# A change to a kernel

A Trainium2 kernel in raw Bass. Each change is traced through the code before it is run; then its result is given, and at the end why.

## The inputs

From the reference program:

~~~python
D_MODEL = 1024
BATCH = 1
SEQ = 1024
DEPTH = 2
DEC_BATCH = 1
DEC_SEQ = 64
PAST_LEN = 512
CHUNK = 64
HEAD_DIM = 64
N_EVEN = (DEPTH + 1) // 2
N_ODD = DEPTH // 2
EPS = 1e-6
ROPE_THETA = 10000.0
A_HEADS = 8
A_KV_HEADS = 2
IDX_HEADS = 8
IDX_DIM = 64
IDX_W_SCALE = (IDX_HEADS * IDX_DIM) ** -0.5
TOPK_MAX = 256
QBLOCK = 128
B_HEADS = 8
B_LEFT_CHUNKS = 8
B_WINDOW = B_LEFT_CHUNKS * CHUNK
B_MAX_REL = 128
C_HEADS = 16
C_KV_HEADS = 2
C_WINDOW = 128
C_LEFT_CHUNKS = C_WINDOW // CHUNK
D_FF = -(-8 * D_MODEL // (3 * 256)) * 256
EVEN_SIZES = (A_HEADS * HEAD_DIM, A_KV_HEADS * HEAD_DIM, A_KV_HEADS * HEAD_DIM,
              IDX_HEADS * IDX_DIM, IDX_DIM, IDX_HEADS,
              B_HEADS * HEAD_DIM, B_HEADS * HEAD_DIM, B_HEADS * HEAD_DIM)
EVEN_IN = (A_HEADS + 2 * A_KV_HEADS + 3 * B_HEADS) * HEAD_DIM + (IDX_HEADS + 1) * IDX_DIM + IDX_HEADS
EVEN_OUT = (A_HEADS + B_HEADS) * HEAD_DIM
ODD_IN = (C_HEADS + 2 * C_KV_HEADS) * HEAD_DIM
~~~

The reference program's inputs, by name, type and shape:

~~~text
x_prompt: float32 [1, 1024, 1024]
x_sample: float32 [1, 64, 1024]
cache_a_k: float32 [1, 1, 512, 2, 64]
cache_a_v: float32 [1, 1, 512, 2, 64]
cache_a_kidx: float32 [1, 1, 512, 64]
cache_b_k: float32 [1, 1, 512, 8, 64]
cache_b_v: float32 [1, 1, 512, 8, 64]
cache_c_k: float32 [1, 1, 128, 2, 64]
cache_c_v: float32 [1, 1, 128, 2, 64]
norm_mix: float32 [2, 1024]
norm_ffn: float32 [2, 1024]
w_in_even: float32 [1, 1024, 2888]
w_out_even: float32 [1, 1024, 1024]
a_q_norm: float32 [1, 64]
a_k_norm: float32 [1, 64]
idx_k_norm: float32 [1, 64]
b_q_norm: float32 [1, 64]
b_k_norm: float32 [1, 64]
b_rel_bias: float32 [1, 8, 257]
w_in_odd: float32 [1, 1024, 1280]
w_out_odd: float32 [1, 1024, 1024]
c_q_norm: float32 [1, 64]
c_k_norm: float32 [1, 64]
c_sinks: float32 [1, 16]
w_ffn_in: float32 [2, 1024, 5632]
w_ffn_out: float32 [2, 2816, 1024]
~~~

## The kernel

This version passes the check below. Parts that the changes do not touch are left out, as marked.

~~~python
from contextlib import ExitStack
import concourse.bass as bass
import numpy as np
from concourse import mybir
F32 = mybir.dt.float32
F32R = mybir.dt.float32r
BF16 = mybir.dt.bfloat16
I32 = mybir.dt.int32
ALU = mybir.AluOpType
ACT = mybir.ActivationFunctionType
AX = mybir.AxisListType
P = 128
D = 1024
KT = D // P
CHUNK = 64
HD = 64
SAMPLE, PROMPT, PAST = 64, 1024, 512
NTOK = SAMPLE + PROMPT
TILES = 1 + PROMPT // P
# ... lines 20 to 23 left out
TOPK_P, TOPK_S = 256, 144
MASKED = -1e30
SW = 512
IDX_SCALE = 512 ** -0.5
EVEN_GROUPS = [("ikv", 328, 3, 3), ("iq", 512, 0, 8), ("aq", 512, 8, 8),
               ("bq", 512, 8, 0), ("bk", 512, 8, 0), ("bv", 512, 0, 0)]
ODD_GROUPS = [("ckv", 256, 2, 2), ("cq0", 512, 8, 8), ("cq1", 512, 8, 8)]
def tile_cols(t):
    return (0, P) if t == 0 else (SAMPLE + P * (t - 1), SAMPLE + P * t)
def cuts_for(col_end):
    return 1 + max(i for i, (c0, _) in enumerate(CUTS) if c0 < col_end)
TOPK_TILES = [0] + list(range(3, TILES))
def score_width(t):
    return PAST + SAMPLE if t == 0 else P * t
PIECES = []
# ... lines 39 to 46 stand in the diff
_o = 0
for _t in TOPK_TILES:
    SCORE_OFF[_t] = _o
# ... lines 50 to 76 stand in the diff
        self.heads = 16 if kind == "C" else 8
        self.group = 4 if kind == "C" else 2
        self.steps = self.heads // self.group
        self.og_steps = 2 if kind == "C" else 4
        if kind == "A":
            self.blocks = list(range(8, 13)) if t == 0 else list(range(t))
        elif kind == "B":
            self.blocks = list(range(8, 13)) if t == 0 else list(range(max(0, t - 5), t))
        else:
            self.blocks = [8, 9] if t == 0 else list(range(max(0, t - 2), t))
        self.width = P * len(self.blocks) - (P - SAMPLE if t == 0 else 0)
# ... lines 88 to 93 left out
class Plan:
# ... lines 95 to 98 left out
        self.first = [sum(x.steps for x in jobs[:j]) for j in range(len(jobs) + 1)]
# ... lines 100 to 125 left out
    def bank_uses(self, j, what):
# ... lines 127 to 129 left out
        return [(what, j, i) for i in range(2 if job.kind == "C" else 1)]
    def last_step(self, g):
        j, i = self.groups[g]
        return self.first[j] + (i + 1) * self.jobs[j].og_steps - 1
    def groups_of(self, j):
        return sum(1 for x in self.groups if x[0] <= j)
    def probs_moved(self, n, x):
        return self.pt_base[n] + 1 + max(k for k, g in enumerate(self.pt_groups[n]) if any(u[0] == x for u in g))
    def count(self, kinds, use):
        return sum(1 for u in self.uses[:self.use_no[use] + 1] if u[0] in kinds)
# ... lines 140 to 156 stand in the diff
            done += 1
        out.append(done)
    return out
def spread_over_steps(done):
    free, start = [], {}
    for s, (j, i) in enumerate(EVEN_PLAN.steps):
        job = EVEN_PLAN.jobs[j]
        if job.kind == "A" and i == 0:
            start[job.t] = s
        free.append(max(680 * len(job.blocks), 2500) - 2.2 * job.width - 500)
    last = min(start[t] for t in TOPK_GROUPS[-1]) - 1
    todo = sum(item_cost(k) for k in range(done, len(ITEMS)))
    ratio, credit, out = todo / sum(free[:last]), 0, []
# ... lines 170 to 176 stand in the diff
    return out
UNIT_SHARE = 0.90
ITEMS_BY_UNIT = spread_over_units()
ITEMS_BY_STEP = spread_over_steps(ITEMS_BY_UNIT[-1])
def band_block(b):
    return (b - 8 if b >= 8 else 5 + b) % 6
def build(nc, a):
    ctx = ExitStack()
    with ctx:
# ... lines 186 to 191 left out
            def cut(self, name, shape, dt=F32):
                size = (int(np.prod(shape[1:])) * 4 + 31) // 32 * 32
                for s in self.spans:
                    if s[1] - s[0] >= size:
                        t = nc.alloc_sbuf_tensor_at(name, shape, dt, offset=s[0])
                        s[0] += size
                        return t
                raise ValueError(f"no room for {name}: {size} in {self.spans}")
        whole = Region((base, top))
# ... lines 201 to 217 left out
        neg_max = whole.cut("neg_max", [P, 6, 4])
        row_sum = whole.cut("row_sum", [P, 2, 16])
        row_inv = whole.cut("row_inv", [P, 8])
        raw_max = whole.cut("raw_max", [P, 6, 4])
        sink_e = whole.cut("sink_e", [P, 2, 16])
        cut_var = whole.cut("cut_var", [P, 3])
        cut_rstd = whole.cut("cut_rstd", [P, 3])
        tok_var = whole.cut("tok_var", [P, TILES])
        tok_rstd = whole.cut("tok_rstd", [P, TILES])
# ... lines 227 to 234 stand in the diff
        raw_at = whole.spans[0][0]
        raw = whole.cut("raw", [P, 4, SW])
        ring_hi_at = whole.spans[0][0]
        ring_hi = whole.cut("ring_hi", [P, RING, SW], F32R)
        ring_lo_at = whole.spans[0][0]
        ring_lo = whole.cut("ring_lo", [P, RING, SW], F32R)
        rest_at = whole.spans[0][0]
        xt_at = (top - KT * NTOK * 4) // 64 * 64
        xT = nc.alloc_sbuf_tensor_at("xT", [P, KT, NTOK], F32, offset=xt_at)
# ... lines 244 to 267 left out
        pr = Region((rest_at, xt_at))
        p_sq = pr.cut("p_sq", [P, 512])
        p_yn = pr.cut("p_yn", [P, 2, 512])
        p_rot = pr.cut("p_rot", [P, 512])
        p_out = pr.cut("p_out", [P, 3, 512])
# ... lines 273 to 278 stand in the diff
        hi_4, hi_8, hi_16 = [ring_hi_at + x * slot for x in (4, 8, 16)]
        lo_4, lo_8 = [ring_lo_at + x * slot for x in (4, 8)]
        idx_at = rest_at + 7 * 512 * 4
        count_flags, mask_flags, mask_cum = [], [], []
        for n, (at, at_2) in enumerate(((rest_at + 2048, rest_at + 6144), (raw_at, raw_at + 4096))):
            count_flags.append(nc.alloc_sbuf_tensor_at(f"count_flags{n}", [P, 2, 1024], BF16, offset=at))
            mask_cum.append(nc.alloc_sbuf_tensor_at(f"mask_cum{n}", [P, 1024], F32, offset=at))
            mask_flags.append(nc.alloc_sbuf_tensor_at(f"mask_flags{n}", [P, 1024], BF16, offset=at_2))
# ... lines 287 to 299 left out
        bias = [(behind_all if h < 7 else stream).cut(f"bias{h}", [P, 640]) for h in range(8)]
# ... lines 301 to 312 left out
        def bank(i):
            return s_banks[i // 2][:, 512 * (i % 2):512 * (i % 2) + 512] if i < 4 else banks[i - 4][:, :]
        def sem(name):
            return ctx.enter_context(nc.semaphore(name))
# ... lines 317 to 324 left out
        hi_done = sem("hi_done")
        lo_done = sem("lo_done")
# ... lines 327 to 349 left out
        ixt_mm = sem("ixt_mm")
        ixt_out = sem("ixt_out")
        piece_mm = sem("piece_mm")
        piece_relu = sem("piece_relu")
        piece_w = sem("piece_w")
# ... lines 355 to 360 stand in the diff
        silu_made = sem("silu_made")
        h_made = sem("h_made")
        h_hi_made = sem("h_hi_made")
        h_lo_made = sem("h_lo_made")
        dn_mm = sem("dn_mm")
# ... lines 366 to 400 left out
        EVEN0, OUT0, ODD0, OUT1 = 0, 6, 8, 11
        half_of = [0, 1, 0, 1, 0, 1, 0, 1, 0, 1, 0, 1, 0]
        half_of[OUT1], half_of[OUT1 + 1] = 0, 1
        FFN_SLICES = FGROUPS * 12
        first_slice = [8 * g + (FFN_SLICES if g >= ODD0 else 0) for g in range(len(groups))]
# ... lines 406 to 408 left out
        def wait_group(eng, g):
            if g < OUT0:
                eng.wait_ge(unit_mm, TILES * (g + 1))
            elif ODD0 <= g < OUT1:
                eng.wait_ge(unit_mm, TILES * (OUT0 + g - ODD0 + 1))
            else:
                layer = int(g >= OUT1)
                eng.wait_ge(out_mm, 24 * layer + (24 if g in (OUT0, OUT1) else 20))
        def group_free(eng, g):
            before = [x for x in range(g) if half_of[x] == half_of[g]]
            if before:
                wait_group(eng, before[-1])
# ... lines 421 to 429 left out
        def load_slice(eng, i, src, width):
            if i >= 4:
                eng.wait_ge(lo_done, i - 3)
            eng.dma_start(raw[:, i % 4, 0:width], src).then_inc(raw_in[i % 4], 16)
        def split_hi(eng, i, sl, width):
            eng.wait_ge(raw_in[i % 4], 16 * (i // 4 + 1))
            eng.activation(ring_hi[:, sl, 0:width], raw[:, i % 4, 0:width], ACT.Copy).then_inc(hi_done, 1)
        def split_lo(eng, i, sl, width):
            eng.wait_ge(hi_done, i + 1)
            eng.tensor_tensor(ring_lo[:, sl, 0:width], raw[:, i % 4, 0:width],
                              ring_hi[:, sl, 0:width].bitcast(F32), ALU.subtract).then_inc(lo_done, 1)
        def group_slices(fn, eng, g, ks):
            for k in ks:
                src, width = groups[g][k]
# ... lines 444 to 454 left out
        def stores(layer, u):
# ... lines 456 to 459 left out
            if name == "ikv":
                out.append((scr["akv"][t], (64, 320), slice(0, P)))
                pre, at = ("s", slice(0, 64)) if t == 0 else ("p", slice(r0, r0 + P))
# ... lines 463 to 465 left out
            elif name in ("aq", "bq", "bk", "bv"):
                out.append((scr[name][t], (0, 512), slice(0, P)))
                if name in ("bk", "bv") and (t == 0 or t >= 5):
                    at = slice(0, 64) if t == 0 else slice(r0 - 512, r0 - 512 + P)
# ... lines 470 to 537 left out
        def load_job(eng, layer, j):
# ... lines 539 to 543 left out
            if job.kind == "B" and job.t >= 2:
                done = job_of(plan.jobs, "B", job.t - 2)
# ... lines 546 to 548 left out
        def load_ffn(eng, layer):
            w1, w2 = a["w_up"][layer], a["w_down"][layer]
            first = ffn_slice[layer]
# ... lines 552 to 569 left out
        def _(sp):
# ... lines 571 to 592 left out
            wait_group(sp, OUT0 - 1)
# ... lines 594 to 598 left out
            for h in range(8):
                sp.dma_start(bias[h][:], a["bias"][:, h, :]).then_inc(bias_in, 16)
            for j in range(2, len(EVEN_JOBS)):
                load_job(sp, 0, j)
            sp.wait_ge(topk_step, len(ITEMS))
# ... lines 604 to 644 left out
        def pe_norm_spread(pe, n, c):
            pe.wait_ge(diag_made, 3 * (n // 2) + c + 1)
            pe.matmul(bank(5 + c)[:, 0:384], ones[:], n_diag[:], start=True, stop=True).then_inc(rstd_spread, 1)
# ... lines 648 to 653 left out
        def pe_index_transpose(pe, u):
# ... lines 655 to 666 left out
            else:
                for i in range(4):
                    mm = pe.transpose(bank(3)[:, P * i:P * i + P], p_out[:, v % 3, P * i:P * i + P], ident[:])
            mm.then_inc(ixt_mm, 1)
        def ixt_no(v):
            return sum(1 for x in range(v) if UNITS[0][x][0] == 0 or UNITS[0][x][1] in TOPK_TILES)
        def ik_pair(v):
            return p_out[:, v % 3, 384:512]
        def pe_piece(pe, i):
            t, h, c, w, _ = PIECES[i]
            if i == 0:
# ... lines 678 to 688 stand in the diff
                width = (EVEN_GROUPS, ODD_GROUPS)[layer][g][1]
                c0, c1 = tile_cols(t)
                uu = UBASE[layer] + u
                if uu >= 3:
                    pe.wait_ge(unit_read, uu - 2)
                if layer and u < 3:
                    pe.wait_ge(dn_add, 24 * FGROUPS - 3 + u)
                out = bank(uu % 3)[:, 0:width]
                for k in range(KT):
                    if g == 0:
                        wait_xn(pe, n_norm, 8 * (cuts_for(c1) - 1) + k)
                    if t == 0:
                        pe.wait_ge(lo_done, first_slice[g0 + g] + k + 1)
# ... lines 702 to 758 left out
        def pe_attention(pe, layer):
            plan, s, b_ = plans[layer], asem[layer], (eb, cb)[layer]
            n_steps = len(plan.steps)
            def transposes(use):
                what, j, i = use
                job, n = plan.jobs[j], plan.use_no[use]
                if n:
                    before = plan.uses[n - 1]
                    if before[0] == "o":
                        pe.wait_ge(s.o_scaled, plan.count("o", before))
                    else:
                        pe.wait_ge(s.qk_out, plan.count("qk", before))
                if what == "o":
                    pe.wait_ge(s.inv_wide, plan.count("o", use))
# ... lines 773 to 849 left out
        def pe_out_project(pe, layer, g0, n_norm):
            plan, s = plans[layer], asem[layer]
            pe.wait_ge(s.o_lo, len(plan.groups))
            for v in range(24):
# ... lines 854 to 857 left out
                for k in range(KT):
                    if v in (0, 4):
                        pe.wait_ge(lo_done, first_slice[g0 + m // 4] + k + 1)
                    sl, col = 8 * half_of[g0 + m // 4] + k, P * (m % 4)
# ... lines 862 to 870 left out
        def pe_ffn(pe, layer, n_norm):
            first = ffn_slice[layer]
            ub, db = 6 * FGROUPS * layer, 24 * FGROUPS * layer
            def up(par, n, i, peeled):
                for f in range(2):
                    for c, (c0, w) in enumerate(CUTS):
# ... lines 877 to 881 left out
                        for part in range(2):
                            out = bank(2 * (q % 2) + part)[:, 0:w]
                            for k in range(KT):
                                if peeled and f == 0 and part == 0:
                                    wait_xn(pe, n_norm, 8 * c + k)
                                if q == 0 and part == 0:
                                    pe.wait_ge(lo_done, i + (k + 1))
                                col, sl = 256 * part + P * f, 8 * peeled + k
# ... lines 890 to 896 left out
            def down(par, n, i, d, last):
                pe.wait_ge(h_lo_made, n)
                for v in range(24):
# ... lines 900 to 903 left out
                    for f in range(2):
                        if m in (0, 4) and c == 0:
                            pe.wait_ge(lo_done, i + (2 * f + m // 4 + 1))
                        sl = 8 + 2 * f + m // 4
                        col = P * (m % 4)
# ... lines 909 to 928 left out
        TOK_MADE = 4
        def norm_square(eng, n, q):
# ... lines 931 to 936 left out
            if n == 0:
                eng.tensor_tensor(n_sq[:, q % 2, 0:w], x, x, ALU.mult).then_inc(sq_made, 1)
# ... lines 939 to 958 left out
        def act_gained_hi(act, n, q):
            c, k = divmod(q, KT)
            c0, w = CUTS[c]
            if n and q % 2 == 0:
                if q >= 4:
                    wait_xn(act, n, q - 4)
                act.activation(n_y[:, q // 2 % 2, 0:w], xT[:, k, c0:c0 + w], ACT.Copy, scale=norm_gain[:, n, k:k + 1])
            act.activation(act_hi[:, k, c0:c0 + w], xT[:, k, c0:c0 + w], ACT.Copy,
                           scale=norm_gain[:, n, k:k + 1]).then_inc(xn_hi, 1)
        def act_store(act, layer, v):
            if 0 <= v < len(UNITS[layer]):
# ... lines 970 to 975 stand in the diff
                name, width, nh, nr, _ = spec(layer, u)
                uu = UBASE[layer] + u
                act_store(act, layer, u - 2)
                if nh:
                    act.wait_ge(unit_mm, uu + 1)
# ... lines 981 to 983 left out
                    sq = act.activation(p_sq[:, 0:64 * nh], bank(uu % 3)[:, 0:64 * nh], ACT.Square)
                    if copied((name,)):
# ... lines 986 to 992 left out
                        sq = act.activation(p_out[:, u % 3, c0:c0 + 128], bank(uu % 3)[:, c0:c0 + 128], ACT.Copy,
                                            scale=tok_rstd[:, t:t + 1])
                        if name == "ikv":
                            sq = act.activation(idx_w[:, t, :], bank(uu % 3)[:, 320:328], ACT.Copy,
                                                scale=tok_idx[:, t:t + 1])
                    sq.then_inc(unit_sq, 1)
# ... lines 999 to 1004 stand in the diff
                        gg, tt = UNITS[0][v]
                        if gg == 0:
                            dst = ikT[:, 1536:1600] if tt == 0 else ikT[:, P * (tt - 1):P * tt]
                            src = bank(3)[:, 0:SAMPLE if tt == 0 else P]
                        else:
                            dst, src = iqT[:, TOPK_TILES.index(tt), :, :].rearrange("p a b -> p (a b)"), bank(3)
                        act.activation(dst, src, ACT.Copy).then_inc(ixt_out, 1)
                    for i in range(pieces_by(u - 1), pieces_by(u)):
                        tt, h, c, w, _ = PIECES[i]
# ... lines 1014 to 1020 stand in the diff
                        o = SCORE_OFF[tt] + c
# ... lines 1022 to 1027 stand in the diff
            plan, s, b_ = plans[layer], asem[layer], (eb, cb)[layer]
            n_steps = len(plan.steps)
            def bank7(use):
                what, j, i = use
                job, n = plan.jobs[j], plan.use_no[use]
                act.wait_ge(s.tr_mm, n + 1)
                if what == "q":
                    if j >= 2:
                        act.wait_ge(s.qk_mm, plan.first[j - 1])
                    act.activation(b_["qT"][:, j % 2, 512 * i:512 * i + 512], bank(7), ACT.Copy).then_inc(s.qk_out, 1)
                    return
                cols = SAMPLE if job.t == 0 else P
                if job.kind == "B":
                    if job.t >= 2:
                        act.wait_ge(s.qk_mm, plan.first[job_of(plan.jobs, "B", job.t - 2) + 1])
# ... lines 1043 to 1050 left out
            def copy_out(g):
# ... lines 1052 to 1054 left out
                act.activation(b_["y"][:, :], bank(6), ACT.Copy).then_inc(s.o_copy, 1)
# ... lines 1056 to 1065 left out
            def exps(n):
# ... lines 1067 to 1070 left out
                if job.kind == "C":
                    act.wait_ge(s.mx, 2 * n + 2)
                    for x in range(4):
                        L = b_["L"][n % 3][:, 256 * x:256 * x + w]
                        at = 4 * i + 2 * (x % 2) + x // 2
                        act.activation(L, L, ACT.Exp, bias=neg_max[:, n % 6, x:x + 1], scale=HD ** -0.5,
                                       accum_out=row_sum[:, j % 2, at:at + 1])
# ... lines 1078 to 1081 left out
                for x in range(2):
                    act.wait_ge(s.logit, 2 * n + x + 1)
                    L = b_["L"][(2 * n + x) % 3][:, 0:w]
                    act.activation(L, L, ACT.Exp, bias=neg_max[:, n % 6, x:x + 1], scale=-1.0,
                                   accum_out=row_sum[:, j % 2, 2 * i + x:2 * i + x + 1]).then_inc(s.prob, 1)
            def probs_out(m):
                job = plan.jobs[plan.steps[m][0]]
                for x, group in enumerate(plan.pt_groups[m]):
# ... lines 1090 to 1096 left out
                    act.activation(b_["PT"][:, c:c + w], bank(4 + no % 2)[:, 0:w], ACT.Copy).then_inc(s.pt_out, 1)
            for use in plan.early[-1]:
                bank7(use)
            for n in range(n_steps + plan.tail):
                for use in plan.early[n]:
                    bank7(use)
                if n and plan.late[n - 1]:
                    out_hi(plan.group_no[plan.late[n - 1][0][1:]])
                if 0 <= n - plan.tr_lag < n_steps:
                    probs_out(n - plan.tr_lag)
# ... lines 1107 to 1113 stand in the diff
            group_slices(split_hi, act, g0, range(4, KT))
            group_slices(split_hi, act, g0 + 1, range(KT))
            def up_slices(v):
                if v >= 20:
                    if v == 20:
                        wait_group(act, g0 + 1)
# ... lines 1120 to 1125 left out
        def act_ffn(act, layer):
            ub, db = 6 * FGROUPS * layer, 24 * FGROUPS * layer
            def pieces(par, n, fresh=False, between=lambda q: None):
                for q in range(6):
# ... lines 1130 to 1134 left out
                    act.activation(silu_out[:, q % 2, 0:w], bank(2 * (q % 2))[:, 0:w], ACT.Silu).then_inc(silu_made, 1)
# ... lines 1136 to 1141 left out
            wait_group(act, (OUT0, OUT1)[layer])
# ... lines 1143 to 1160 left out
        def _(act):
# ... lines 1162 to 1166 left out
                    act_gained_hi(act, 0, 8 * c + k)
                    if c == 0 and k % 2 == 0:
                        load_x(act, 1 + k // 4, 4 * (k // 2 % 2))
                    if c == 0:
                        group_slices(split_hi, act, 0, [k])
            act_project(act, 0, EVEN0)
            group_slices(split_hi, act, OUT0, range(4))
            act.wait_ge(piece_add, len(PIECES))
            act_attention(act, 0)
            act_out_project(act, 0, OUT0, 1)
            act_ffn(act, 0)
            act_project(act, 1, ODD0)
            group_slices(split_hi, act, OUT1, range(4))
            act_attention(act, 1)
            act_out_project(act, 1, OUT1, 3)
            act_ffn(act, 1)
        def pool_project(pool, layer, g0):
            n_groups = len((EVEN_GROUPS, ODD_GROUPS)[layer])
            def tables(u):
                name, width, nh, nr, t = spec(layer, u)
# ... lines 1187 to 1198 left out
                for dst, src, gn in ((cos_g, cos, gains), (sin_g, sin, gains_sw)):
                    ins = pool.tensor_tensor(
# ... lines 1201 to 1203 left out
                ins.then_inc(unit_tab, 1)
            def token_rstd(c):
                ts, done = slice(3 * c, 3 * c + 3), TOK_MADE * (3 * layer + c)
                pool.wait_ge(tok_mean, 3 * layer + c + 1)
                pool.tensor_tensor(tok_rstd[:, ts], tok_var[:, ts], neg_half[:, 0:3], ALU.pow).then_inc(tok_made, 1)
                pool.wait_ge(tok_made, done + 1)
                pool.tensor_tensor(tok_r2[:, ts], tok_rstd[:, ts], tok_rstd[:, ts], ALU.mult).then_inc(tok_made, 1)
                pool.wait_ge(tok_made, done + 2)
                pool.tensor_scalar(tok_r2[:, ts], tok_r2[:, ts], 1.0 / HD, None, ALU.mult).then_inc(tok_made, 1)
                pool.tensor_scalar(tok_idx[:, ts], tok_rstd[:, ts], IDX_SCALE, None, ALU.mult).then_inc(tok_made, 1)
                pool.wait_ge(tok_made, done + TOK_MADE)
            def rstd(u):
                name, width, nh, nr, t = spec(layer, u)
# ... lines 1217 to 1224 left out
                pool.tensor_scalar(hr, head_ss[:, b, 0:nh], tok_r2[:, t:t + 1], EPS,
                                   ALU.mult, ALU.add).then_inc(unit_rstd, 1)
# ... lines 1227 to 1229 left out
                pool.tensor_scalar(hr, hr, tok_rstd[:, t:t + 1], None, ALU.mult).then_inc(unit_rstd, 1)
            tables(0)
            for u, (g, t) in enumerate(UNITS[layer]):
# ... lines 1233 to 1239 left out
                if layer == 0:
                    for i in range(pieces_by(u - 1), pieces_by(u)):
# ... lines 1242 to 1246 left out
                        if h:
                            pool.tensor_tensor(score[:, o:o + w], score[:, o:o + w], relu_w[:, i % 2, 0:w],
                                               ALU.add).then_inc(piece_add, 1)
                        else:
                            if tt and c + w == score_width(tt):
                                sc = score[:, o + w - P:o + w]
                                ins = pool.tensor_tensor(sc, sc, band_mask[:, 512:640], ALU.add)
                            else:
                                ins = pool.engine_nop()
                            ins.then_inc(piece_add, 1)
# ... lines 1257 to 1327 left out
        def dve_norm_acc(dve, n, c, k):
# ... lines 1329 to 1331 left out
            done = 7 * (3 * n + c) + k - 1
# ... lines 1333 to 1335 left out
            if k == 1:
                if n % 2 and c:
                    dve.wait_ge(sq_summed, 3 * (n // 2) + c)
                first = n_sq[:, (q - 1) % 2, 0:w]
            else:
                dve.wait_ge(sq_acc, done)
                first = acc
            dve.tensor_tensor(acc, first, n_sq[:, q % 2, 0:w], ALU.add).then_inc(sq_acc, 1)
        def dve_norm_rstd(dve, n, c):
            no = 3 * (n // 2) + c + 1
            dve.wait_ge(sq_summed, no)
            dve.tensor_scalar(cut_var[:], bank(5 + c)[:, 384:387], 1.0 / D, EPS, ALU.mult, ALU.add).then_inc(var_made, 1)
            dve.wait_ge(rstd_made, no)
            dve.tensor_tensor(n_diag[:].rearrange("p (i t) -> p i t", i=3),
                              ident[:].rearrange("p (o t) -> p o t", o=1).to_broadcast([P, 3, P]),
                              cut_rstd[:].rearrange("p (i o) -> p i o", o=1).to_broadcast([P, 3, P]),
                              ALU.mult).then_inc(diag_made, 1)
        def dve_norm_y(dve, n, q):
# ... lines 1354 to 1359 left out
            dve.scalar_tensor_tensor(n_y[:, q % 2, 0:w], xT[:, k, c0:c0 + w], norm_gain[:, n, k:k + 1],
                                     bank(5 + c)[:, 0:w], ALU.mult, ALU.mult).then_inc(y_made, 1)
# ... lines 1362 to 1383 left out
        def dve_token_mean(dve, layer, c):
            ts = slice(3 * c, 3 * c + 3)
            dve.wait_ge(tok_sum, 3 * layer + c + 1)
            dve.tensor_scalar(tok_var[:, ts], bank(5 + c)[:, ts], 1.0 / D, EPS, ALU.mult, ALU.add).then_inc(tok_mean, 1)
        def topk_item(dve, k, phase):
            what, g, t, bit = ITEMS[k]
            tiles = TOPK_GROUPS[g]
            g0 = TOPK_TILES.index(tiles[0])
            gs = slice(g0, g0 + len(tiles))
# ... lines 1393 to 1429 stand in the diff
                ins = dve.tensor_scalar(flags, sc, kth_t, None, ALU.is_equal)
            elif what == "scan":
                ins = dve.tensor_tensor_scan(cum, flags, flags, 0.0, ALU.add, ALU.bypass)
            elif what == "first":
                ins = dve.scalar_tensor_tensor(flags, cum, topk_left[:, c:c + 1], flags, ALU.is_le, ALU.mult)
            elif what == "select":
                ins = dve.scalar_tensor_tensor(flags, sc, kth_t, flags, ALU.is_gt, ALU.add)
            else:
                ins = dve.tensor_scalar(sc, flags, -1.0, -MASKED, ALU.add, ALU.mult)
            ins.then_inc(topk_step, 1)
        def dve_project(dve, layer):
            n_units = len(UNITS[layer])
            def sums(u):
                name, width, nh, nr, t = spec(layer, u)
                if nh:
                    n = count_units(normed, layer, u)
                    dve.wait_ge(unit_sq, n)
                    dve.tensor_reduce(head_ss[:, n % 2, 0:nh], p_sq[:, 0:64 * nh].rearrange("p (h d) -> p h d", h=nh),
                                      AX.X, ALU.add).then_inc(unit_ss, 1)
            def finish(u):
                name, width, nh, nr, t = spec(layer, u)
# ... lines 1451 to 1462 left out
                if nh:
# ... lines 1464 to 1467 left out
                    dve.tensor_tensor(heads(yn), heads(ps[:, 0:cols]), r, ALU.mult).then_inc(unit_read, 1)
                elif nr:
                    dve.tensor_scalar(yn, ps[:, 0:cols], tok_rstd[:, t:t + 1], None, ALU.mult).then_inc(unit_read, 1)
                else:
                    dve.tensor_scalar(out, ps[:, 0:cols], tok_rstd[:, t:t + 1], None, ALU.mult).then_inc(unit_read, 1)
# ... lines 1473 to 1476 left out
                if not nr:
                    g = gains[gain_of(name)][:, 0:64].rearrange("p (o d) -> p o d", o=1).to_broadcast([P, hn, HD])
                    dve.tensor_tensor(heads(out), heads(yn), g, ALU.mult).then_inc(unit_out, 1)
# ... lines 1480 to 1489 left out
                dve.tensor_tensor(r2[:, :, 0:32], y2[:, :, 32:64], s_[:, :, 0:32], ALU.mult).then_inc(unit_rot, 1)
                dve.tensor_tensor(r2[:, :, 32:64], y2[:, :, 0:32], s_[:, :, 32:64], ALU.mult).then_inc(unit_rot, 1)
                dve.wait_ge(unit_rot, 2 * n)
                ins = dve.tensor_tensor(out, out, p_rot[:, 0:cols], ALU.add)
                if name == "ikv":
                    ins.then_inc(unit_rot2, 1)
                    dve.wait_ge(unit_rot2, u + 1)
                    dve.tensor_copy(p_out[:, u % 3, 384:448], p_out[:, u % 3, 0:64])
                    ins = dve.tensor_copy(p_out[:, u % 3, 448:512], p_out[:, u % 3, 0:64])
                ins.then_inc(unit_out, 1)
            for u in range(n_units):
# ... lines 1501 to 1503 left out
                if u:
                    if layer == 0 and ITEMS_BY_UNIT[u - 1]:
                        dve.wait_ge(topk_step, ITEMS_BY_UNIT[u - 1])
# ... lines 1507 to 1517 left out
        def dve_attention(dve, layer):
# ... lines 1519 to 1536 left out
            def mask_logits(n):
# ... lines 1538 to 1541 left out
                if job.kind == "C":
                    if n >= 3:
                        dve.wait_ge(s.pt_mm, plan.pt_base[n - 2])
                    L = b_["L"][n % 3][:, :].rearrange("p (h x) -> p h x", h=4)[:, :, 0:w]
# ... lines 1546 to 1557 left out
                for x in range(2):
                    head = 2 * i + x
                    if job.kind == "B":
# ... lines 1561 to 1566 left out
                        add = bias[head][:, first_col:first_col + w]
                    elif job.t in (1, 2):
                        add = band_mask[:, first_col:first_col + w]
                    else:
                        if head == 0:
                            dve.wait_ge(topk_step, MASK_DONE[job.t])
                        add = score[:, SCORE_OFF[job.t]:SCORE_OFF[job.t] + w]
# ... lines 1574 to 1589 left out
            for i in range(3):
                if layer == 0:
                    ins = dve.memset(b_["L"][i][:, 512 + SAMPLE:640], 0.0)
# ... lines 1593 to 1717 left out
    row, col = np.arange(P)[:, None] // CHUNK, np.arange(640)[None, :] // CHUNK
    d["band_mask"] = np.where((col >= row) & (col <= 8 + row), 0.0, MASKED).astype(f)
    col = np.arange(256)[None, :] // CHUNK
# ... lines 1721 to 1772 left out
~~~

## The check

Each version is built for the chip and then run in the instruction-level simulator with its race detector on. The run must end, and the outputs must be finite and agree with the reference within bounds. A version can fail by a data race, a semaphore race, a deadlock, NaN or inf, wrong values, a read of memory that it has not written, or a refusal by the build. The simulator fills memory that was never written with NaN and refuses most reads of bytes that still belong to an earlier tile. The race detector takes semaphore waits and drains, with what follows from them, as order. Queue order serves between TensorE's matmuls and transposes, except in the row-tile case below; on another engine it does not order a compute instruction's write after an earlier compute instruction's read, whatever the distance. It also counts as data races, when nothing orders them, two engines on one PSUM bank and 32-partition quadrant, reads included; two matmuls from different row tiles of one tiling mode into one bank and quadrant; and two Pool instructions in which different Q7 cores both read or both write the same 16 partitions, the cores being counted from each operand's start partition. A wait on an engine's compute instruction covers its earlier compute instructions. Most reads of SBUF or PSUM bytes last written under another tensor's name are refused, padding included.

## Change 1, to the kernel above

~~~diff
--- before.py
+++ after.py
@@ -39,8 +39,8 @@
 for _t in TOPK_TILES:
     _n = score_width(_t)
     _parts = [(0, _n)] if _n <= 512 else [(0, _n // 2), (_n // 2, _n // 2)]
-    for _h in range(8):
-        for _i, (_c, _w) in enumerate(_parts):
+    for _i, (_c, _w) in enumerate(_parts):
+        for _h in range(8):
             PIECES.append((_t, _h, _c, _w, _h == 7 and _i == len(_parts) - 1))
 PIECE_END = {p[0]: i + 1 for i, p in enumerate(PIECES)}
 SCORE_OFF = {}
@@ -50,27 +50,35 @@
     _o += score_width(_t)
 SCORE_COLS = _o
 TOPK_GROUPS = [[0, 3, 4], [5, 6], [7, 8]]
+SIGN_TILES = (0, 6, 8)
 ITEMS = []
+SIGN_COUNTS = []
+SIGN_AFTER = []
 for _g, _tiles in enumerate(TOPK_GROUPS):
-    for _b in [-1] + list(range(30, -1, -1)):
-        _counts = [("count", _g, _t, _b) for _t in _tiles]
-        if _b != -1:
-            _counts[1:1] = [("take", _g, None, _b)]
-        ITEMS += _counts
-        if 0 in _tiles:
-            ITEMS += [("enough_sample", _g, None, _b)]
-        ITEMS += [("enough", _g, None, _b)]
-        if _b:
-            ITEMS += [("candidate", _g, None, 30 if _b == -1 else _b - 1)]
-    ITEMS += [("take", _g, None, -2)]
+    _ts = next(_t for _t in _tiles if _t in SIGN_TILES)
+    _plain = [_t for _t in _tiles if _t != _ts]
+    ITEMS += [("count", _g, _t, -1) for _t in _tiles]
+    ITEMS += [("enough", _g, _t, -1) for _t in (_ts, _plain)] + [("candidate", _g, None, -1)]
+    for _b in range(30, -1, -1):
+        SIGN_COUNTS.append((_ts, _b))
+        SIGN_AFTER.append(len(ITEMS))
+        ITEMS += [("count", _g, _t, _b) for _t in _plain]
+        ITEMS += [("enough", _g, _plain, _b), ("enough_sign", _g, _ts, _b), ("candidate", _g, None, _b)]
+    ITEMS += [(_w, _g, _ts, -3) for _w in ("part", "step", "next", "count", "enough_next", "fix")]
     ITEMS += [("count", _g, _t, -2) for _t in _tiles] + [("left", _g, None, -2)]
     for _t in _tiles:
         ITEMS += [(_w, _g, _t, -2) for _w in ("equal", "scan", "first", "select", "mask")]
 MASK_CHAIN = ("scan", "first", "select", "mask")
 MASK_DONE = {x[2]: k + 1 for k, x in enumerate(ITEMS) if x[0] == "mask"}
+SIGN_NO = {(_t, _b): _i + 1 for _i, (_t, _b) in enumerate(SIGN_COUNTS)}
+def inside_round(k):
+    return ITEMS[k][0] in MASK_CHAIN or ITEMS[k][3] >= -1 and k and ITEMS[k - 1][:2] != ("candidate", ITEMS[k][1]) \
+        and ITEMS[k - 1][1] == ITEMS[k][1]
+def sign_counts_by(done):
+    return sum(1 for x in ITEMS[:done] if x[0] == "enough_sign")
 FIRST_PIECE_UNIT = 12
 def pieces_by(u):
-    return min(len(PIECES), max(0, (u - FIRST_PIECE_UNIT + 1) * 7 // 2))
+    return min(len(PIECES), max(0, (u - FIRST_PIECE_UNIT + 1) * 7 // 4 * 2))
 class Job:
     def __init__(self, kind, t):
         self.kind, self.t = kind, t
@@ -140,17 +148,18 @@
 EVEN_PLAN, ODD_PLAN = Plan(EVEN_JOBS, 1, 2), Plan(ODD_JOBS, 2, 3)
 def item_cost(k):
     what, _, t, _ = ITEMS[k]
-    return 170 + (score_width(t) if t is not None else 0)
+    wide = what in ("count", "equal", "scan", "first", "select", "mask")
+    return 170 + (score_width(t) if wide else 60)
 def spread_over_units():
     done, out, credit = 0, [], 0
     for u in range(len(EVEN_GROUPS) * TILES):
         _, width, nh, nr = EVEN_GROUPS[u // TILES]
         made = [PIECES[i][3] for i in range(pieces_by(u - 1), pieces_by(u))]
-        pe_time = 10 * width + sum(1.7 * w for w in made)
+        pe_time = 10 * width + sum(0.85 * w for w in made)
         cols = HD * max(nh, nr) if nh or nr else width
         passes = 1 + 2 * bool(nh) + 3 * bool(nr)
         credit = min(credit, 3000) + pe_time * UNIT_SHARE - passes * cols - 500
-        while done < len(ITEMS) and (credit > 0 or ITEMS[done][0] in MASK_CHAIN):
+        while done < len(ITEMS) and (credit > 0 or inside_round(done)):
             if pieces_by(u - 2) < PIECE_END[TOPK_GROUPS[ITEMS[done][1]][-1]]:
                 break
             credit -= item_cost(done)
@@ -170,7 +179,7 @@
     for s in range(len(free)):
         credit += free[s] * ratio
         due = max([MASK_DONE[t] for t in TOPK_TILES if start[t] <= s + 1] + [0])
-        while done < len(ITEMS) and (credit > 0 or done < due):
+        while done < len(ITEMS) and (credit > 0 or done < due or inside_round(done)):
             credit -= item_cost(done)
             done += 1
         out.append(done)
@@ -227,8 +236,9 @@
         tok_r2 = whole.cut("tok_r2", [P, TILES])
         tok_idx = whole.cut("tok_idx", [P, TILES])
         n_topk = len(TOPK_TILES)
-        kth, candidate, at_least, topk_k, topk_left = [
-            whole.cut(n, [P, n_topk]) for n in ("kth", "candidate", "at_least", "topk_k", "topk_left")]
+        kth, at_least, sign_sum, kth_step, kth_next, topk_k, topk_left = [
+            whole.cut(n, [P, n_topk])
+            for n in ("kth", "at_least", "sign_sum", "kth_step", "kth_next", "topk_k", "topk_left")]
         enough = whole.cut("enough", [P, n_topk], I32)
         act_hi = whole.cut("act_hi", [P, KT, NTOK], F32R)
         act_lo = whole.cut("act_lo", [P, KT, NTOK], F32R)
@@ -273,6 +283,9 @@
         ikT = pr.cut("ikT", [P, 1600])
         relu_w = pr.cut("relu_w", [P, 2, 512])
         relu_o = pr.cut("relu_o", [P, 2, 512])
+        sign_out = [nc.alloc_sbuf_tensor_at(f"sign_out{n}", [P, 1024], BF16, offset=at)
+                    for n, at in enumerate((pr.spans[0][0], raw_at + 6144))]
+        assert pr.spans[0][0] + 2048 <= xt_at
         xr = Region((xt_at, top))
         score = xr.cut("score", [P, SCORE_COLS])
         iqT = xr.cut("iqT", [P, len(TOPK_TILES), 4, P])
@@ -355,6 +368,7 @@
         piece_add = sem("piece_add")
         idxcache_in = sem("idxcache_in")
         topk_step = sem("topk_step")
+        sign_made = sem("sign_made")
         out_mm = sem("out_mm")
         out_add = sem("out_add")
         upf_mm = sem("upf_mm")
@@ -678,11 +692,11 @@
                 pe.wait_ge(idxcache_in, 32)
             if h == 0 and c == 0:
                 pe.wait_ge(ixt_out, ixt_no(TILES + t) + 1)
-            if i >= 2:
-                pe.wait_ge(piece_relu, i - 1)
+            if i >= 4 and i % 2 == 0:
+                pe.wait_ge(piece_relu, i - 2)
             r = 64 * (h % 2)
             k0 = (1024 if t == 0 else 0) + c
-            pe.matmul(bank(4 + i % 2)[:, 0:w], iqT[r:r + 64, TOPK_TILES.index(t), h // 2, :],
+            pe.matmul(bank(4 + i % 4)[:, 0:w], iqT[r:r + 64, TOPK_TILES.index(t), h // 2, :],
                       ikT[r:r + 64, k0:k0 + w], start=True, stop=True).then_inc(piece_mm, 1)
         def pe_project(pe, layer, n_norm, g0):
             for u, (g, t) in enumerate(UNITS[layer]):
@@ -970,6 +984,12 @@
                 act.wait_ge(unit_out, UBASE[layer] + v + 1)
                 for dst, (c0, c1), rows in stores(layer, v):
                     act.dma_start(dst, p_out[rows, v % 3, c0:c1]).then_inc(stored[v % 3], 16)
+        def act_sign(act, i, phase):
+            t, b = SIGN_COUNTS[i]
+            c, w = TOPK_TILES.index(t), score_width(t)
+            act.wait_ge(topk_step, SIGN_AFTER[i])
+            act.activation(sign_out[phase][:, 0:w], score[:, SCORE_OFF[t]:SCORE_OFF[t] + w], ACT.Sign,
+                           bias=kth[:, c:c + 1], scale=-1.0, accum_out=sign_sum[:, c:c + 1]).then_inc(sign_made, 1)
         def act_project(act, layer, g0):
             n_groups = len((EVEN_GROUPS, ODD_GROUPS)[layer])
             for u, (g, t) in enumerate(UNITS[layer]):
@@ -999,6 +1019,7 @@
                 if t < KT and g + 1 < n_groups:
                     group_slices(split_hi, act, g0 + g + 1, [t])
                 if layer == 0:
+                    signs = range(sign_counts_by(ITEMS_BY_UNIT[u - 1] if u else 0), sign_counts_by(ITEMS_BY_UNIT[u]))
                     v = u - 2
                     if 0 <= v < 2 * TILES and (UNITS[0][v][0] == 0 or UNITS[0][v][1] in TOPK_TILES):
                         act.wait_ge(ixt_mm, ixt_no(v) + 1)
@@ -1014,7 +1035,7 @@
                         act.wait_ge(piece_mm, i + 1)
                         if i >= 2:
                             act.wait_ge(piece_w, i - 1)
-                        act.activation(relu_o[:, i % 2, 0:w], bank(4 + i % 2)[:, 0:w], ACT.Relu).then_inc(piece_relu, 1)
+                        act.activation(relu_o[:, i % 2, 0:w], bank(4 + i % 4)[:, 0:w], ACT.Relu).then_inc(piece_relu, 1)
                         act.wait_ge(piece_relu, i + 1)
                         if i >= 2:
                             act.wait_ge(piece_add, i - 1)
@@ -1022,6 +1043,8 @@
                         dst = relu_w[:, i % 2, 0:w] if h else score[:, o:o + w]
                         act.activation(dst, relu_o[:, i % 2, 0:w], ACT.Copy,
                                        scale=idx_w[:, tt, h:h + 1]).then_inc(piece_w, 1)
+                    for i in signs:
+                        act_sign(act, i, 0)
             act_store(act, layer, len(UNITS[layer]) - 2)
             act_store(act, layer, len(UNITS[layer]) - 1)
         def act_attention(act, layer):
@@ -1107,7 +1130,15 @@
                 for use in plan.late[n]:
                     copy_out(plan.group_no[use[1:]])
                 if n < n_steps:
+                    signs = []
+                    if layer == 0:
+                        done = ITEMS_BY_STEP[n - 1] if n else ITEMS_BY_UNIT[-1]
+                        signs = range(sign_counts_by(done), sign_counts_by(ITEMS_BY_STEP[n]))
+                    for i in signs[:1]:
+                        act_sign(act, i, 1)
                     exps(n)
+                    for i in signs[1:]:
+                        act_sign(act, i, 1)
         def act_out_project(act, layer, g0, n_norm):
             pl, s = plans[layer], asem[layer]
             act.wait_ge(s.pv_mm, len(pl.steps))
@@ -1393,37 +1424,56 @@
             if k == 0 or ITEMS[k - 1][1] != g:
                 dve.wait_ge(piece_add, PIECE_END[tiles[-1]])
             before = k
-            if what == "count" and k and ITEMS[k - 1][0] in ("count", "take") and bit >= -1 and ITEMS[k - 1][3] == bit:
-                before = k - 1
-                if tiles.index(t) == 1 and bit >= 0:
-                    before = k - 2
-            elif what == "count" and k and ITEMS[k - 1][0] == "count":
-                before = k - 1
-            elif what == "take" and bit >= 0:
-                before = k - 1
-            elif what == "enough" and ITEMS[k - 1][0] == "enough_sample":
-                before = k - 1
+            if what in ("count", "enough", "enough_sign") and k and ITEMS[k - 1][3] == bit:
+                if what == "count" and ITEMS[k - 1][0] == "count":
+                    before = k - 1
+                elif what == "enough" and ITEMS[k - 1][0] == "enough":
+                    before = k - 1
+                elif what == "enough_sign":
+                    before = k - 1
             if before > 0:
                 dve.wait_ge(topk_step, before)
-            if t is not None:
+            if what in ("count", "equal", "scan", "first", "select", "mask"):
                 c, w = TOPK_TILES.index(t), score_width(t)
                 sc = score[:, SCORE_OFF[t]:SCORE_OFF[t] + w]
                 kth_t, flags, cum = kth[:, c:c + 1], mask_flags[phase][:, 0:w], mask_cum[phase][:, 0:w]
+            elif what in ("part", "step", "next", "enough_sign", "enough_next", "fix"):
+                c = TOPK_TILES.index(t)
+                col = slice(c, c + 1)
             if what == "count":
-                bound, op = (candidate, ALU.is_ge) if bit >= 0 else (kth, ALU.is_ge if bit == -1 else ALU.is_gt)
-                ins = dve.tensor_scalar(count_flags[phase][:, tiles.index(t) % 2, 0:w], sc, bound[:, c:c + 1], None, op, ALU.add,
-                                        accum_out=at_least[:, c:c + 1])
+                bound = kth_next if bit == -3 else kth
+                ins = dve.tensor_scalar(count_flags[phase][:, tiles.index(t) % 2, 0:w], sc, bound[:, c:c + 1], None,
+                                        ALU.is_gt if bit == -2 else ALU.is_ge, ALU.add, accum_out=at_least[:, c:c + 1])
             elif what == "candidate":
-                ins = dve.scalar_tensor_tensor(candidate[:, gs].bitcast(I32), kth[:, gs].bitcast(I32), 1 << bit,
-                                               enough[:, gs], ALU.bitwise_xor, ALU.bitwise_xor)
-            elif what in ("enough", "enough_sample"):
-                es = slice(0, 1) if what == "enough_sample" else slice(max(g0, 1), gs.stop)
-                op, factor = (ALU.is_lt, -1.0) if bit < 0 else (ALU.is_ge, float(1 << bit))
-                ins = dve.tensor_scalar(enough[:, es], at_least[:, es], float(TOPK_S if es.start == 0 else TOPK_P),
-                                        factor, op, ALU.mult)
-            elif what == "take":
-                ins = dve.tensor_tensor(kth[:, gs].bitcast(I32), kth[:, gs].bitcast(I32), enough[:, gs],
-                                        ALU.bitwise_xor)
+                if bit:
+                    ins = dve.scalar_tensor_tensor(kth[:, gs].bitcast(I32), kth[:, gs].bitcast(I32),
+                                                   1 << (30 if bit < 0 else bit - 1), enough[:, gs],
+                                                   ALU.bitwise_xor, ALU.bitwise_xor)
+                else:
+                    ins = dve.tensor_tensor(kth[:, gs].bitcast(I32), kth[:, gs].bitcast(I32), enough[:, gs],
+                                            ALU.bitwise_xor)
+            elif what == "enough":
+                ts = t if isinstance(t, list) else [t]
+                es = slice(TOPK_TILES.index(ts[0]), TOPK_TILES.index(ts[-1]) + 1)
+                ins = dve.tensor_scalar(enough[:, es], at_least[:, es], float(TOPK_P if ts[0] else TOPK_S),
+                                        -1.0 if bit < 0 else float(1 << bit), ALU.is_lt, ALU.mult)
+            elif what == "enough_sign":
+                dve.wait_ge(sign_made, SIGN_NO[(t, bit)])
+                short = score_width(t) - 2 * (TOPK_P if t else TOPK_S)
+                ins = dve.tensor_scalar(enough[:, col], sign_sum[:, col], float(short) + 0.25, float(1 << bit),
+                                        ALU.is_gt, ALU.mult)
+            elif what == "part":
+                ins = dve.tensor_scalar(kth_step[:, col], kth[:, col], 0.7 * 2.0 ** -23, None, ALU.mult)
+            elif what == "step":
+                ins = dve.scalar_tensor_tensor(kth_step[:, col], kth[:, col], -0.7 * 2.0 ** -23, kth_step[:, col],
+                                               ALU.mult, ALU.max)
+            elif what == "next":
+                ins = dve.tensor_tensor(kth_next[:, col], kth_step[:, col], kth[:, col], ALU.add)
+            elif what == "enough_next":
+                ins = dve.tensor_scalar(at_least[:, col], at_least[:, col], float(TOPK_P if t else TOPK_S), None, ALU.is_ge)
+            elif what == "fix":
+                ins = dve.scalar_tensor_tensor(kth[:, col], kth_step[:, col], at_least[:, col], kth[:, col],
+                                               ALU.mult, ALU.add)
             elif what == "left":
                 ins = dve.tensor_tensor(topk_left[:, gs], topk_k[:, gs], at_least[:, gs], ALU.subtract)
             elif what == "equal":
~~~

### Trace

1. Hunks in order.
- PIECES becomes part-outer, head-inner.
- ITEMS gets one "sign tile" per group (0, 6, 8), new item kinds, SIGN_COUNTS/SIGN_AFTER/SIGN_NO and `inside_round`. `pieces_by` becomes even.
- Cost models and both spread loops change.
- Small tensors: `candidate` goes; `sign_sum`, `kth_step`, `kth_next` come.
- `sign_out` is placed after `relu_o` (phase 0) and at `raw_at + 6144` (phase 1).
- Semaphore `sign_made` is added.
- Piece matmuls use banks 4 to 7 with a paired `piece_relu` wait.
- `act_sign` is added in project and attention. `topk_item` is rewritten.

2. PIECES. Widths are 576, 384, 512, 640, 768, 896, 1024, giving 16+8+8+16·4 = 96 pieces. Each part starts at h=0, which writes `score`; later heads add. Does Pool now need add i-1 finished before add i? Tiles 3 and 4 have one part and already ran in that order in the passing kernel. The Pool waits are left out, so this rests on those tiles.

3. `pieces_by`: u=12 gives 2, u=13 gives 6, u=14 gives 10, u=16 gives 16, u=39 gives 96. It is never above the old (u-11)*7//2. Piece 16 (tile 3) comes at u=17, and its transpose is copied by ACT at u=14. No piece number moves earlier.

4. Banks. i=4 (bank 4) waits `piece_relu` 2, so relus 0 and 1 are done, which covers i=5 on bank 5. i=6 waits 4, covering banks 6 and 7. i=94 waits 92. The new wait is never stricter than the old i-1, so it adds no cycle. Now i%2 equals h%2, so a bank always gets the same row tile.

5. Banks 6 and 7 are new here. Earlier user: `dve_token_mean` reads `bank(5+c)`. At u=12 PE has waited `unit_read` 10, and units 6 to 8 need `tok_rstd` from the c=2 mean, so those reads are over. Later user: attention's first bank 7 transpose skips the `if n:` wait at n=0. ACT's last relu is at u=39; the `bk` units to u=44 pass `unit_sq`, DVE, then `unit_read`; PE waits `unit_read` 51 at u=53. Ordered.

6. Round boundaries. `inside_round(k)` is false only at a group's first item, right after a candidate, or at bits -3/-2 outside the mask chain. Both loops hence stop between rounds, and `sign_counts_by` gives ACT exactly the chunk's rounds. The `break` in the unit loop can only fire at a group's start.

7. Handshake. `SIGN_AFTER[i]` is the item count before the round, i.e. after the candidate that wrote `kth`. ACT waits for it, reads `kth`, writes `sign_sum`. `enough_sign` waits `sign_made` `SIGN_NO`, and only then does the candidate rewrite `kth`. The next sign waits for that candidate, which orders the rewrites of `sign_sum` and of `sign_out`. `score` is complete because DVE waited `piece_add` at the group's start.

8. `before`, group 0.
- Bit -1: counts for 0, 3, 4 use flag halves 0, 1, 0. The third waits k-1, so the first is done.
- The first "enough" follows a count and waits k. The second waits k-1, meaning all counts.
- In a round: count 3 waits k, count 4 waits k-1 (candidate done), "enough" waits k, "enough_sign" k-1, candidate k. The two enoughs write disjoint columns.
- Bits -3 and -2: each dependent item waits k; adjacent final counts use distinct halves, with the third again a step behind.

Same-engine read-after-write is covered by semaphore, as the Trainium skill's VectorE page requires.

9. Slices: `_plain` is [3,4], [5], [7], each contiguous. With t=0, `TOPK_P if t else TOPK_S` gives 144.

10. Values. The ScalarE page gives func(scale·in+bias), so the sum is n_lt - n_gt = w - 2·n_gt - n_eq. Without ties, fewer than K at or above means sum ≥ w-2K+2, above short+0.25. Suspicion: with n_eq=1 and exactly K, the sum is w-2K+1, so the test says "not enough". The search then ends one ulp below the true value. The last six sign-tile items address this.

11. Fix. The step is 0.7·2^-23·|kth|, i.e. 0.7 to 1.4 ulp, rounding to one ulp. At 2-ulp it rounds to 2; at -1.0 it is 1.4 half-ulps and rounds to one. `kth_next` is counted exactly; "fix" computes step·flag + kth with the same rounding. For kth = 0 the step is 0 and kth stays 0, reached from an exact bit -1 count. Larger ties end at the value or one ulp under, both repaired.

12. Negative branch: 0 ^ -1 ^ 2^30 = 0xBFFFFFFF; "too few" restores the bit and raises the magnitude. Correct. The last candidate is a plain xor with `enough`. Candidates stay finite for ordinary scores, and masked -1e30 only counts as less.

13. Operand rules: Sign with a [P,1] fp32 bias, BF16 output and fp32 `accum_out` is legal in SBUF; the sums are integers up to 1024. Sign widths 576, 768, 1024 fit 1024. `sign_out` is never read, and every new small column is written before its read.

14. Space. Small tensors grow by 2·32 = 64 bytes. `pr` holds 14336+6400+4096+4096 = 28928 bytes, then 2048 more, total 30976. `top` and many cuts are unseen, so the new assert cannot be settled.

15. `sign_out1` covers raw slot 3 (6144..8192), while phase 1 flags hold slots 0 to 2. The later raw load waits `topk_step` len(ITEMS), after every sign. The first write needs slice 51 split; DVE already reuses slots 0 to 2, whose last slice is 50. The wait covering 51 is left out. `sign_out0` against attention loads may also rest on unseen SP waits; DVE itself has passed every sign of its chunk.

16. Deadlock? In a step the first sign precedes `exps(n)` and the rest follow it, needing `logit` of step n. This is safe if DVE masks logits n before items n. The `due` rule, `start[t] <= s + 1`, fits items placed after the masking. In project, ACT at unit u needs `unit_out` u-1, PE, and Pool adds, while DVE's items of u sit before finish(u). The exact DVE order is left out.

17. Weighing: no printed line fails. The riskiest new access is ACT's read of `kth` and write of `sign_sum`, closed by `dve.wait_ge(sign_made, SIGN_NO[(t, bit)])` with `act.wait_ge(topk_step, SIGN_AFTER[i])`. Remaining risk is a race on the `sign_out` bytes, or a cycle in the unseen DVE order. The forecast is a pass.

Verdict before the run: it passes the check (chance of passing: 76 in 100).

### Result

The version failed with a data race.

~~~text
RaceCondition: Single-core race (core 0)
WRITE(sign_out1_116) without proper synchronization with prior op READ(raw_93) which is Pool instruction #352, but this WRITE is only synchronized with Pool instructions through #348.
Prior Instruction I-24191 :  PL TensorTensor wait:S[hi_done]>=52 out=[dt.float32r@ring_lo_95_set+1536:[[8192, 128], [1, 512]]] in=[dt.float32@raw_93_set+1536:[[2048, 128], [1, 512]], dt.float32@ring_hi_94_set+1536:[[8192, 128], [1, 512]]] op=AluOpType.subtract  update:S[lo_done]++1
Current Instruction I-19995 : ACT Activation wait:S[topk_step]>=263 out=[dt.bfloat16@sign_out1_116_set:[[1024, 128], [1, 768]], dt.float32@sign_sum_85_set+4:[[7, 128], [1, 1]]] in=[dt.float32@score_117_set+2112:[[4800, 128], [1, 768]], dt.float32@kth_83_set+4:[[7, 128], [1, 1]], -1, 0] func=ActivationFunctionType.Sign  update:S[sign_made]++1
~~~

## Trying a fix

Step 15 names it: `hi_done` >= 52 is slice 51's low split reading raw slot 3, and the ACT write of `sign_out1`, behind `topk_step` >= 263, has no order after it. ACT must wait for `lo_done` 52 once, before attention, as only phase 1 uses that slot.

~~~diff
--- before.py
+++ after.py
@@ -1204,4 +1204,5 @@
             group_slices(split_hi, act, OUT0, range(4))
             act.wait_ge(piece_add, len(PIECES))
+            act.wait_ge(lo_done, first_slice[OUT0] + 4)
             act_attention(act, 0)
             act_out_project(act, 0, OUT0, 1)
~~~

`first_slice[OUT0] + 4` is 48 + 4 = 52, so the wait covers Pool instruction #352 and, through its own `hi_done` wait, ACT's split of slot 3. ACT has issued that split already, and Pool likely splits before its attention work, so a cycle is unlikely. Later slices come after `topk_step` reaches `len(ITEMS)`, behind every sign. What remains is a hidden race on `sign_out0` against unseen attention loads, or a wait cycle in the DVE order. Chance of passing: 80 in 100.

The patched version passed the check.

The run confirms that the added wait closes the race and that the check finds no other fault; the patched version was not run on a chip. It cures the fault and keeps the whole change. It orders somewhat more than it must: ACT's first `bank7` copies now also wait for slice 51's split, though a wait just before the first phase 1 `act_sign` would do. The forecast's order for later slices rests partly on left-out lines.

## Why change 1 failed

The deciding rule is the check's: a write on another engine needs semaphore waits or drains that order it after the earlier read. Before the change, the printed rewrites of this slot came through `load_slice`, behind its `lo_done` wait.

A chip could be harmed: the Trainium skill's architecture page says engines run independently and unsynchronised access is a real hazard. Sign values read as raw data would spoil the low half of an output-projection weight slice. No run showed such corrupted values; the check stopped at the race.

The trace in hindsight. Step 15 went wrong. It found the right bytes and the right slice, then stopped at "The wait covering 51 is left out", and step 17 turned that into a pass. It assumed that some wait covered slot 3. The printed code argued otherwise: DVE's phase 1 flags end at `raw_at` + 6144, so the old protection had to reach only slice 50, and slot 3 was new ground. ACT's calls are printed, from `split_hi` of slices 48 to 51 through `piece_add` to `act_attention`, with no `lo_done`. `piece_add` cannot stand in for it, since the last pieces belong to unit 39, long before the end of the projection.

Steps 14 to 16 left the space, `sign_out0` and deadlock open; the patched version passes with the layout and the DVE order as they were.

To carry over. When a scratch buffer is laid over a ring slot, list the last accesses to those exact bytes on every engine and find the waits, direct or through another engine, that order the new writer after them. A wait that protected the neighbouring slots need not reach this one.
